# A change to a kernel

A Trainium2 kernel in Tile. Each change is traced through the code before it is run; then its result is given, and at the end why.

## The inputs

From the reference program:

~~~python
D_MODEL = 1024
BATCH = 1
SEQ = 1024
DEPTH = 1
CHUNK = 64
Q_BLOCK = 128
D_MIX = D_MODEL
DIFF_HEADS = 4
DIFF_QK_DIM = 64
DIFF_V_DIM = 2 * DIFF_QK_DIM
DIFF_WIDTH = DIFF_HEADS * DIFF_V_DIM
MLA_HEADS = 4
MLA_Q_RANK = 256
MLA_KV_RANK = 128
MLA_NOPE_DIM = 128
MLA_ROPE_DIM = 64
MLA_QK_DIM = MLA_NOPE_DIM + MLA_ROPE_DIM
MLA_V_DIM = 128
MLA_WIDTH = MLA_HEADS * MLA_V_DIM
ROPE_THETA = 10000.0
REL_BUCKETS = 32
REL_MAX_DIST = 128
RMS_EPS = 1e-6
NEG_INF = -1e30
COL_DIFF_Q = DIFF_HEADS * 2 * DIFF_QK_DIM
COL_DIFF_K = DIFF_HEADS * 2 * DIFF_QK_DIM
COL_DIFF_V = DIFF_WIDTH
COL_MLA_CQ = MLA_Q_RANK
COL_MLA_CKV = MLA_KV_RANK
COL_MLA_KR = MLA_ROPE_DIM
COL_GATE = D_MIX
IN_COLS = COL_DIFF_Q + COL_DIFF_K + COL_DIFF_V + COL_MLA_CQ + COL_MLA_CKV + COL_MLA_KR + COL_GATE
kernel_name = "hybrid_diffattn_mla_parallel_heads"
_drawn_inputs = setup_inputs
def setup_inputs(seed: int = 0) -> dict:
    key = jax.random.key(seed)
    ks = jax.random.split(key, 24)
    f32 = jnp.float32
    nrm = lambda k, shape, s: jax.random.normal(k, shape, f32) * s
    gain = lambda k, shape: 1.0 + 0.1 * jax.random.normal(k, shape, f32)
    x = jax.random.normal(ks[0], (BATCH, SEQ, D_MODEL), f32)
    c = jax.random.normal(ks[1], (BATCH, D_MODEL), f32)
    offset = jax.random.randint(ks[2], (BATCH, 1), 0, 1024, dtype=jnp.int32) * CHUNK
    positions = (offset + jnp.arange(SEQ, dtype=jnp.int32)[None, :]).astype(jnp.int32)
    return {
        "x": x,
        "c": c,
        "positions": positions,
        "rel_bias": nrm(ks[3], (REL_BUCKETS, DIFF_HEADS), 0.5),
        "ada_w": nrm(ks[4], (DEPTH, D_MODEL, 3 * D_MODEL), 0.5 * D_MODEL ** -0.5),
        "ada_b": nrm(ks[5], (DEPTH, 3 * D_MODEL), 0.02),
        "norm_g": gain(ks[6], (DEPTH, D_MODEL)),
        "w_in": nrm(ks[7], (DEPTH, D_MODEL, IN_COLS), D_MODEL ** -0.5),
        "diff_q_norm": gain(ks[8], (DEPTH, DIFF_QK_DIM)),
        "diff_k_norm": gain(ks[9], (DEPTH, DIFF_QK_DIM)),
        "diff_lambda": nrm(ks[10], (DEPTH, 4, DIFF_QK_DIM), 0.1),
        "diff_sub_norm": gain(ks[11], (DEPTH, DIFF_V_DIM)),
        "mla_q_a_norm": gain(ks[12], (DEPTH, MLA_Q_RANK)),
        "mla_kv_a_norm": gain(ks[13], (DEPTH, MLA_KV_RANK)),
        "w_uq": nrm(ks[14], (DEPTH, MLA_Q_RANK, MLA_HEADS * MLA_QK_DIM), MLA_Q_RANK ** -0.5),
        "w_uk": nrm(ks[15], (DEPTH, MLA_KV_RANK, MLA_HEADS * MLA_NOPE_DIM), MLA_KV_RANK ** -0.5),
        "w_uv": nrm(ks[16], (DEPTH, MLA_KV_RANK, MLA_HEADS * MLA_V_DIM), MLA_KV_RANK ** -0.5),
        "mla_q_norm": gain(ks[17], (DEPTH, MLA_QK_DIM)),
        "mla_k_norm": gain(ks[18], (DEPTH, MLA_QK_DIM)),
        "w_out": nrm(ks[19], (DEPTH, D_MIX, D_MODEL), D_MIX ** -0.5),
    }
def setup_inputs(seed=0):
    import zlib
    import numpy as np
    out = dict(_drawn_inputs(seed))
    spreads = {}
    factors = {'rel_bias': 3.541,
     'ada_b': 5.018,
     'norm_g': 4.028,
     'diff_q_norm': 8.0,
     'diff_k_norm': 8.0,
     'diff_lambda': 8.0,
     'diff_sub_norm': 4.566,
     'mla_q_a_norm': 8.0,
     'mla_kv_a_norm': 8.0,
     'w_uq': 4.119,
     'w_uk': 4.461,
     'mla_q_norm': 8.0,
     'mla_k_norm': 8.0}
    for name, (base, spread) in spreads.items():
        noise = np.random.default_rng([zlib.crc32(name.encode()), seed]).standard_normal(out[name].shape)
        drawn = base * np.exp(spread * noise) if base else spread * noise
        out[name] = __import__('jax').numpy.asarray(drawn.astype(out[name].dtype))
    for name, factor in factors.items():
        out[name] = (out[name] * factor).astype(out[name].dtype)
    return out
~~~

## The kernel

This version passes the check below. Parts that the changes do not touch are left out, as marked.

~~~python
import math
from contextlib import ExitStack
import concourse.bass as bass
import concourse.tile as tile
from concourse import mybir
from concourse.masks import make_identity
F32 = mybir.dt.float32
F32R = mybir.dt.float32r
I32 = mybir.dt.int32
AF = mybir.ActivationFunctionType
ALU = mybir.AluOpType
AX = mybir.AxisListType
PSUM = bass.MemoryType.PSUM
DRAM = bass.MemoryType.DRAM
P = 128
S = 1024
D = 1024
NT = S // P
KT = D // P
EPS = 1e-6
BIG = 2.0 ** 100
MAGIC = 12582912.0
THRESH = (1, 2, 3, 4, 5, 6, 7, 8, 12, 16, 23, 32, 46, 64, 91)
LAM_INIT = 0.8 - 0.6 * math.exp(-0.3 * 0)
CQ, CKV = 256, 128
COL_DQ, COL_DK, COL_DV, COL_MLA, COL_G = 0, 512, 1024, 1536, 1984
INV_2PI_LIMBS = 6
W1 = 7
MID = 4
BANKS = {"a": 2, "b": 3, "c": 2, "t": 1}
GMIN = -88.0
FIRST = "acactc"
FILL = (1, 1, 1, 1, 1, 1, 1, 1, 1, 1, 0, 0)
STAGES = {"st": 2, "mst": 3}
EVAC = 300
WRAW = 5
W_LONG, W_ALL = 3, 8
PARTIAL = 2
ORDER = (12, 13, 14, 16, 15, 17, 18, 19)
M0_LOAD = 10
BIAS_AT = 4
BIAS_BUFS = 2
GAINS = 4
class Fused:
    def __init__(self, ctx, tc, ins, out, general, tagname, flag=None):
        self.flag = flag
        self.ctx, self.tc, self.nc = ctx, tc, tc.nc
        self.i, self.out = ins, out
        self.general = general
        self.pre = tagname
    def pool(self, ctx, name, bufs=1, **kw):
        return ctx.enter_context(self.tc.tile_pool(name=self.pre + name, bufs=bufs, **kw))
    def mm3(self, out, wh, wl, xh, xl, start, stop):
        t = self.nc.tensor
        t.matmul(out, wh, xh, start=start, stop=False)
        t.matmul(out, wh, xl, start=False, stop=False)
        t.matmul(out, wl, xh, start=False, stop=stop)
    def rstd(self, out, ss, scale, pool, tag="rs"):
        a, v = self.nc.scalar.activation, self.nc.vector
        n = out.shape[1]
        x = pool.tile([P, 8], F32, name="rsx", tag=f"{tag}vx", bufs=6)[:, :n]
        t = pool.tile([P, 8], F32, name="rst", tag=f"{tag}vt", bufs=6)[:, :n]
# ... lines 63 to 71 left out
    def act_tables(self):
        self.tc.keep_in_program_order(self.nc.scalar.preload_act_table_set("natural_log_exp_and_others"))
    def constants(self):
        nc, i = self.nc, self.i
        c = self.c = self.pool(self.ctx, "const")
        self.eps_t = c.tile([P, 1], F32, name="eps_t")
        nc.vector.memset(self.eps_t, EPS)
        self.ident_r, self.ones_r = (c.tile([P, P], F32R, name=n) for n in ("ident_r", "ones_r"))
        self.ident, self.ones = (t.bitcast(F32) for t in (self.ident_r, self.ones_r))
    def load_rows(self, d, rows, srcs):
        r = 0
        for src in srcs:
            m = src.shape[1] // P
            d(rows[r : r + m], src.rearrange("o (k p) -> (o k) p", p=P))
            r += m
    def columns(self, out, rows):
        n = rows.shape[0]
        t = self.bank("t", "cols")
        self.nc.tensor.transpose(t[:, 0:n], rows, self.ident[0:n, 0:n])
        self.nc.vector.tensor_copy(out, t[:, 0:n])
    def scratch(self, tag):
        return self.tmp.tile([P, 512], F32, name="scr", tag=tag, bufs=STAGES[tag])
    def load_gains(self, t):
        i = self.i
        d = self.nc.sync.dma_start
        self.gains = t
        srcs = [i["mla_q_a_norm"], i["mla_kv_a_norm"], i["diff_sub_norm"], i["mla_q_norm"][:, 0:P], i["mla_k_norm"][:, 0:P]]
        self.load_rows(d, t[0:6, 768:896], srcs)
        for j, src in enumerate((i["diff_q_norm"], i["diff_k_norm"], i["mla_q_norm"][:, P:], i["mla_k_norm"][:, P:])):
            d(t[:, 64 * j : 64 * j + 64], src.to_broadcast([P, 64]))
        d(t[:, 256:512], i["diff_lambda"].rearrange("o f n -> o (f n)").to_broadcast([P, 256]))
    def gain_products(self):
        nc, c, t = self.nc, self.c, self.gains
        v = nc.vector
        self.gd = c.tile([P, 64], F32, name="gd")
        self.gm = c.tile([P, 64], F32, name="gm")
        cols = c.tile([P, 6], F32, name="cols2")
        self.mqa, self.mkva, self.gsub, self.gmc = cols[:, 0:2], cols[:, 2:3], cols[:, 3:4], cols[:, 4:5]
        self.nlam = c.tile([P, 1], F32, name="nlam")
# ... lines 111 to 126 left out
    def rope_tables(self):
        nc, i, c = self.nc, self.i, self.c
        v = nc.vector
        self.cc = self.tmp.tile([P, NT, 64], F32, name="cc")
        self.sc = self.tmp.tile([P, NT, 64], F32, name="sc")
        parts = [t[:, h * 256 : h * 256 + 256] for t in [self.scratch(tag) for tag in ("mst", "mst", "mst", "st")] for h in range(2)]
        raw = parts.pop()
# ... lines 134 to 145 left out
        def reduce_turns(t):
            v.tensor_scalar(n, t, MAGIC, None, op0=ALU.add)
            v.tensor_scalar(n, n, -MAGIC, None, op0=ALU.add)
            v.tensor_tensor(t, t, n, op=ALU.subtract)
# ... lines 150 to 188 left out
        def series(out, first, last):
            v.tensor_scalar(out, y, (-1.0) ** (last // 2) / math.factorial(last), None, op0=ALU.mult)
            for d in range(last - 2, first, -2):
                stt(out, out, (-1.0) ** (d // 2) / math.factorial(d), y, op0=ALU.add, op1=ALU.mult)
# ... lines 193 to 201 left out
    def prologue(self):
# ... lines 203 to 208 left out
        self.sg_d = spill.tile([8, P, S], F32, name="sg_d")
        self.gate_d = spill.tile([1, D], F32, name="gate_d")
        self.vec_d = spill.tile([2, 4, 512], F32, name="vec_d")
        self.bias_d = spill.tile([2, 4, P, 256], F32, name="bias_d")
        self.md_d = spill.tile([2, 4, P, S], F32, name="md_d")
        self.dk_d, self.dq_d = (spill.tile([8, P, S], F32, name=f"d{n}_d") for n in "kq")
        self.mkp_d, self.mqp_d = (spill.tile([4, P, S], F32, name=f"mp{n}_d") for n in "kq")
        self.mk_d, self.mq_d = (spill.tile([4, P, S], F32, name=f"m{n}_d") for n in "kq")
        self.dv_d, self.mv_d = (spill.tile([4, P, NT, P], F32, name=f"{n}v_d") for n in "dm")
        hp = self.pool(self.hctx, "h")
        xp = self.pool(xctx, "x", side="right")
        ident = xp.tile([P, P], F32, name="ident")
# ... lines 221 to 223 left out
        self.hTh = hp.tile([P, KT, S], F32R, name="hTh")
        xT = [[hp.tile([P, 512], F32, name="xTk", tag="hl", bufs=2 * KT) for _ in range(KT)] for _ in range(2)]
# ... lines 226 to 236 left out
        def load_x(s):
            xt = xp.tile([P, D], F32, name="xt", tag="xt", bufs=NT)
            nc.sync.dma_start(xt, x[:, s, :])
            xs.append(xt)
        def load_ada(k):
            t = xp.tile([P, KT, 2, P], F32, name="ada", tag="ada", bufs=4)
            for h in range(2):
                js = slice(4 * h, 4 * h + 4)
                for g in range(2):
                    nc.sync.dma_start(t[:, js, g, :], ada[:, js, g, k * P : k * P + P])
            adas.append(t)
        self.pctx = ExitStack()
        pt = self.pt = self.pool(self.pctx, "ps0", space=PSUM)
        cols = c.tile([P, 24], F32, name="cols")
        rows = [xp.tile([n, P], F32, name=f"rows{n}") for n in (KT, 3 * KT)]
# ... lines 252 to 254 left out
        sc = self.silu_c = c.tile([P, KT], F32, name="silu_c")
        scz = xp.tile([P, KT, 32], F32, name="scz")
        v.memset(scz, 0.0)
        def silu_columns():
            c_col = c.tile([P, KT], F32, name="c_col")
            self.columns(c_col, rows[0])
            a.activation(sc, c_col, AF.Exp, scale=-1.0)
            v.tensor_scalar(sc, sc, 1.0, None, op0=ALU.add)
            v.reciprocal(sc, sc)
            v.tensor_tensor(sc, sc, c_col, op=ALU.mult)
            v.tensor_copy(scz[:, :, 0], sc)
        ss = c.tile([P, NT], F32, name="ssx")
        rs = c.tile([P, NT], F32, name="rsx")
        self.ab = c.tile([P, KT, 2], F32, name="ab_mod")
        gs = {}
        def gemv(k):
            t = pt.tile([P, 512], F32, name="gv", tag="t", bufs=1)
            for j in range(KT):
                r = slice(32 * (j % 4), 32 * (j % 4) + 32)
                nc.tensor.matmul(t[r, 0:256], scz[:, j], adas[k][:, j].rearrange("p h n -> p (h n)"), start=j < 4, stop=j >= 4)
            gs[k] = xp.tile([P, 2, P], F32, name="gemv", tag="gemv", bufs=2)
            a.copy(gs[k].rearrange("p h n -> p (h n)"), t[:, 0:256])
        def modulation(k):
            g = gs.pop(k)
            m = pt.tile([P, 512], F32, name="mod", tag="t", bufs=1)
            for h in range(2):
                nc.tensor.matmul(m[:, h : h + 1], g[:, h, :], self.ones[:, 0:1], start=True, stop=True)
            ab = self.ab[:, k, :]
            v.tensor_scalar(ab[:, 0:1], m[:, 1:2], adab[:, KT + k : KT + k + 1], 1.0, op0=ALU.add, op1=ALU.add)
            v.tensor_tensor(ab[:, 0:1], ab[:, 0:1], ng[:, k : k + 1], op=ALU.mult)
            v.tensor_tensor(ab[:, 1:2], m[:, 0:1], adab[:, k : k + 1], op=ALU.add)
        def squares(s):
            if s % 2:
                v.tensor_tensor_reduce(
                    out=junk[1], in0=xs[s], in1=xs[s], scale=1.0, scalar=0.0, op0=ALU.mult, op1=ALU.add, accum_out=ss[:, s : s + 1]
                )
            else:
                a.activation(junk[0], xs[s], AF.Square, accum_out=ss[:, s : s + 1])
        def inverse(s, n=2):
            self.rstd(rs[:, s : s + n], ss[:, s : s + n], 1.0 / D, c)
            for j in range(s, s + n):
                v.tensor_scalar(rows_r[:, j % 4], self.ones, rs[:, j : j + 1], None, op0=ALU.mult)
        def spread(b, tag):
            t = bank_for(tag)
            for j in range(4):
                nc.tensor.transpose(t[:, j * P : j * P + P], rows_r[:, j], self.ident)
            v.tensor_copy(rbc[b], t)
        def bank_for(tag):
            return pt.tile([P, 512], F32, name="xT", tag=tag, bufs=BANKS[tag])
        def transposed(b, j, k, t):
            nc.tensor.transpose(t[:, j * P : j * P + P], xs[4 * b + j][:, k * P : k * P + P], self.ident)
        def copied(b, k, t, act=False):
            if act:
                a.copy(xT[b][k], t)
            else:
                v.tensor_copy(xT[b][k], t)
        def modulated(b, k, src=None):
            h32 = xp.tile([P, 512], F32, name="h32", tag="h32", bufs=3)
            sl = slice(512 * b, 512 * b + 512)
            scale, shift = self.ab[:, k, 0:1], self.ab[:, k, 1:2]
            v.scalar_tensor_tensor(h32, xT[b][k] if src is None else src, scale, rbc[b], op0=ALU.mult, op1=ALU.mult)
            a.activation(self.hTh[:, k, sl], h32, AF.Identity, bias=shift)
            self.hTl[b].append(hp.tile([P, 512], F32R, name="hTl", tag="hl", bufs=2 * KT))
            v.scalar_tensor_tensor(self.hTl[b][k], h32, shift, self.hTh[:, k, sl].bitcast(F32), op0=ALU.add, op1=ALU.subtract)
        acc = {}
        def step(k, tiles, between={}):
            n = unit[2]
            hi, lo = unit[0][k], unit[1][k]
            for m, s in enumerate(tiles):
                if m in between:
                    between[m]()
                if k == 0:
                    tag = "aaccbbb"[s]
                    acc[s] = pt.tile([P, 512], F32, name="u1", tag=tag, bufs=BANKS[tag])
# ... lines 329 to 337 left out
        def load(k):
            load_ada(k)
            raws[k] = self.fetch_rows(COL_MLA, k, 448)
# ... lines 341 to 347 left out
        E = mybir.EngineType
        junk = [xp.tile([P, D], F32, name="junk", tag=f"junk{x}") for x in range(2)]
        rows_r = xp.tile([P, 4, P], F32, name="rows_r")
        rbc = [xp.tile([P, 512], F32, name=f"rbc{b}") for b in range(2)]
        split = lambda k: self.split_rows(unit, raws.pop(k), True)
        with self.tc.manual_schedule(engines={E.PE, E.DVE, E.Activation, E.Pool}):
            banks = [bank_for(t) for t in "aaccbb"]
            def turned(b, j, ks):
                for k in ks:
                    transposed(b, j, k, banks[k])
# ... lines 358 to 444 left out
    def bank(self, tag, name):
        return self.pt.tile([P, 512], F32, name=name, tag=tag, bufs=BANKS[tag])
    def fetch_rows(self, col, k, n):
        w = self.i["w_in"][0].rearrange("(k p) n -> p k n", p=P)
        raw = self.wp.tile([P, 512], F32, name="wraw", tag="wraw", bufs=WRAW)[:, :n]
        self.nc.sync.dma_start(raw, w[:, k, col : col + n])
        return raw
    def weight_pair(self):
        pool, bufs = (self.wp, W_LONG) if self.wn % W_ALL < W_LONG else (self.w2, W_ALL - W_LONG)
        self.wn += 1
        return [pool.tile([P, 512], F32R, name=f"w{x}", tag=f"w{x}", bufs=bufs) for x in "hl"]
    def split_rows(self, unit, raw, pool):
        nc = self.nc
        hi, lo, n = unit
        h, l = (t[:, :n] for t in self.weight_pair())
        nc.scalar.copy(h, raw)
        (nc.gpsimd if pool else nc.vector).tensor_tensor(l, raw, h.bitcast(F32), op=ALU.subtract)
        hi.append(h)
        lo.append(l)
    def load_unit(self, col, n):
        unit = [], [], n
        for k in range(KT):
            self.split_rows(unit, self.fetch_rows(col, k, n), k % 2)
        return unit
    def unit_mm(self, acc, s, k, unit):
        hi, lo, n = unit
        sl = slice(s * P, s * P + P)
        self.mm3(acc[:, :n], self.hTh[:, k, sl], self.hTl[s // 4][k][:, (s % 4) * P : (s % 4) * P + P], hi[k][:, :n], lo[k][:, :n], k == 0, k == KT - 1)
    def evac_qk(self, ps, s, dst, gain):
        nc, v, tmp = self.nc, self.nc.vector, self.tmp
        sq = tmp.tile([P, 512], F32, name="sq", tag="sq", bufs=2)
        nc.scalar.activation(sq, ps, AF.Square)
        ss = tmp.tile([P, 8], F32, name="ss", tag="ss", bufs=6)
        v.tensor_reduce(ss, sq.rearrange("p (g n) -> p g n", g=8), axis=AX.X, op=ALU.add)
        r = tmp.tile([P, 8], F32, name="r", tag="r", bufs=6)
        self.rstd(r, ss, 1.0 / 64, tmp)
        x = tmp.tile([P, 8, 64], F32, name="xn", tag="xn", bufs=2)
# ... lines 482 to 484 left out
        xx = tmp.tile([P, 8, 2, 64], F32R, name="xx", tag="xx", bufs=2)
        nc.scalar.copy(xx[:, :, 0], x)
        v.tensor_tensor(xx[:, :, 1], x, xx[:, :, 0].bitcast(F32), op=ALU.subtract)
        def transpose():
            for b in range(2):
                t = self.pt.tile([P, 4, P], F32R, name="kt", tag="t", bufs=1)
                for j in range(4):
                    nc.tensor.transpose(t[:, j, :], xx[:, 4 * b + j].rearrange("p x n -> p (x n)"), self.ident_r)
                self.spill(dst, 4 * b, s, t, a=b == 0)
        return transpose
    def spill(self, dst, h0, s, t, a=True, scale=None, tag="st"):
        nc = self.nc
        st = self.tmp.tile([P, 4, P], F32, name="st", tag=tag, bufs=STAGES[tag])
        src = t.bitcast(F32)
        if scale is not None:
            nc.scalar.activation(st, src, AF.Identity, scale=scale)
        elif a:
            nc.scalar.copy(st, src)
        else:
            nc.vector.tensor_copy(st, src)
        nc.sync.dma_start(dst[h0 : h0 + 4].rearrange("h p t -> p h t")[:, :, s * P : s * P + P], st)
    def evac_v(self, t, s, dst, a):
        st = self.tmp.tile([P, 512], F32, name="vst", tag="vst", bufs=2)
        if a:
            self.nc.scalar.copy(st, t)
        else:
            self.nc.vector.tensor_copy(st, t)
        self.nc.sync.dma_start(dst.rearrange("h p s n -> p h s n")[:, :, s, :], st.rearrange("p (h n) -> p h n", h=4))
    def mla_evac(self, t, s):
        lat = self.lat[s] = self.tmp.tile([P, 448], F32, name="lat", tag="lat", bufs=NT)
        if s % 2 == 0:
            self.nc.scalar.copy(lat, t[:, 0:448])
        else:
            self.nc.vector.tensor_copy(lat, t[:, 0:448])
    def mla_latent(self, s):
        v, a, tmp, lat = self.nc.vector, self.nc.scalar, self.tmp, self.lat[s]
        sq = tmp.tile([P, 512], F32, name="sq", tag="sq", bufs=2)
        ss = tmp.tile([P, 8], F32, name="ss", tag="ss", bufs=6)
        r = tmp.tile([P, 8], F32, name="r", tag="r", bufs=6)
        a.activation(sq[:, 0:CQ], lat[:, 0:CQ], AF.Square, accum_out=ss[:, 0:1])
        a.activation(sq[:, CQ:384], lat[:, CQ:384], AF.Square, accum_out=ss[:, 1:2])
        v.tensor_scalar(ss[:, 0:1], ss[:, 0:1], CKV / CQ, None, op0=ALU.mult)
        self.rstd(r[:, 0:2], ss[:, 0:2], 1.0 / CKV, tmp)
        v.tensor_scalar(lat[:, 0:CQ], lat[:, 0:CQ], r[:, 0:1], None, op0=ALU.mult)
        v.tensor_scalar(lat[:, CQ:384], lat[:, CQ:384], r[:, 1:2], None, op0=ALU.mult)
    def mla_weights(self):
        nc, v, a, i, tmp = self.nc, self.nc.vector, self.nc.scalar, self.i, self.tmp
        def load(src, n, g, nm):
            hi = tmp.tile([P, n], F32R, name=f"{nm}h")
            lo = tmp.tile([P, n], F32R, name=f"{nm}l")
            w = n if n <= 512 else n // 2
            for c0 in range(0, n, w):
                sl = slice(c0, c0 + w)
                raw = self.wp.tile([P, 512], F32, name="wraw", tag="wraw", bufs=WRAW)[:, :w]
                nc.sync.dma_start(raw, src[:, sl])
                a.activation(hi[:, sl], raw, AF.Identity, scale=g)
                v.scalar_tensor_tensor(lo[:, sl], raw, g, hi[:, sl].bitcast(F32), op0=ALU.mult, op1=ALU.subtract)
            return hi, lo
        uq = i["w_uq"][0].rearrange("(k p) n -> p k n", p=P)
# ... lines 544 to 546 left out
    def rope(self, out, src, nh, s):
        g = self.nc.gpsimd
        t = self.tmp.tile([P, 4, 64], F32, name="rt", tag="rt", bufs=1)[:, :nh, :]
        bc = lambda x: x.unsqueeze(1).to_broadcast([P, nh, x.shape[-1]])
        g.tensor_tensor(t[:, :, 0:32], src[:, :, 32:64], bc(self.sc[:, s, 0:32]), op=ALU.mult)
        g.tensor_tensor(t[:, :, 32:64], src[:, :, 0:32], bc(self.sc[:, s, 32:64]), op=ALU.mult)
        g.tensor_tensor(out, src, bc(self.cc[:, s, :]), op=ALU.mult)
        g.tensor_tensor(out, out, t, op=ALU.add)
    def split(self, hi, lo, src):
        g = self.nc.gpsimd
        g.tensor_scalar(hi, src, 1.0, 0.0, op0=ALU.mult, op1=ALU.add)
        g.tensor_tensor(lo, src, hi.bitcast(F32), op=ALU.subtract)
    def mla_tile(self, s):
        nc, v, a, tmp, pt = self.nc, self.nc.vector, self.nc.scalar, self.tmp, self.pt
        lat = self.lat.pop(s)
        kpe = tmp.tile([P, 1, 64], F32, name="kpe", tag="kpe", bufs=1)
        self.rope(kpe, lat[:, 384:448].unsqueeze(1), 1, s)
        kps = tmp.tile([P, 1], F32, name="kps", tag="kps", bufs=4)
        sq = tmp.tile([P, 512], F32, name="sq", tag="msq", bufs=2)
        a.activation(sq[:, 0:64], kpe[:, 0, :], AF.Square, accum_out=kps)
        nc.gpsimd.tensor_tensor(kpe[:, 0, :], kpe[:, 0, :], self.gm, op=ALU.mult)
        t = pt.tile([P, 3, P], F32, name="ct", tag="b", bufs=3)
        for j in range(3):
            nc.tensor.transpose(t[:, j, :], lat[:, j * P : j * P + P], self.ident)
        ch = tmp.tile([P, 3, P], F32R, name="ch", tag="ch", bufs=1)
        cl = tmp.tile([P, 3, P], F32R, name="cl", tag="cl", bufs=1)
# ... lines 573 to 575 left out
        kn = pt.tile([P, 4, P], F32, name="kn", tag="b", bufs=3)
        self.mm3(kn.rearrange("p h n -> p (h n)"), ch[:, 2], cl[:, 2], *self.wk, True, True)
        ksq = tmp.tile([P, 4, P], F32, name="ksq", tag="msq", bufs=2)
        a.activation(ksq, kn, AF.Square)
        kss = tmp.tile([P, 4], F32, name="kss", tag="kss", bufs=4)
        v.tensor_reduce(kss, ksq, axis=AX.X, op=ALU.add)
        v.tensor_scalar(kss, kss, kps[:, 0:1], None, op0=ALU.add)
        kr = tmp.tile([P, 4], F32, name="krs", tag="krs", bufs=4)
        self.rstd(kr, kss, 1.0 / 192, tmp, "mrs")
        kf = tmp.tile([P, 4, P], F32, name="kf", tag="kf", bufs=1)
        v.tensor_tensor(kf, kn, kr.unsqueeze(2).to_broadcast([P, 4, P]), op=ALU.mult)
        kp = tmp.tile([P, 4, 64], F32, name="kp", tag="kp", bufs=1)
# ... lines 588 to 590 left out
        kk = tmp.tile([P, 4, 2, 64], F32R, name="kk", tag="kk", bufs=1)
        self.split(kk[:, :, 0], kk[:, :, 1], kp)
        vv = pt.tile([P, 512], F32, name="vv", tag="b", bufs=3)
        self.mm3(vv, ch[:, 2], cl[:, 2], *self.wv, True, True)
        self.evac_v(vv, s, self.mv_d, True)
        qn = tmp.tile([P, 4, P], F32, name="qn", tag="qn", bufs=1)
        qp = tmp.tile([P, 4, 64], F32, name="qp", tag="qp", bufs=1)
        for b in range(2):
            qq = pt.tile([P, 2, 192], F32, name="qu", tag="b", bufs=3)
# ... lines 600 to 603 left out
            qsq = tmp.tile([P, 2, 192], F32, name="qsq", tag="msq", bufs=2)
            a.activation(qsq, qq, AF.Square)
            qss = tmp.tile([P, 2], F32, name="qss", tag="qss", bufs=4)
            v.tensor_reduce(qss, qsq, axis=AX.X, op=ALU.add)
            qr = tmp.tile([P, 2], F32, name="qrs", tag="qrs", bufs=4)
# ... lines 609 to 613 left out
        qk = tmp.tile([P, 4, 2, 64], F32R, name="qk", tag="qk", bufs=1)
        self.split(qk[:, :, 0], qk[:, :, 1], qp)
        yield
        for dst, src, gain in ((self.mk_d, kf, self.gmc[:, 0:1]), (self.mq_d, qn, None)):
            t = pt.tile([P, 4, P], F32, name="kqt", tag="b", bufs=3)
# ... lines 619 to 622 left out
        for dst, src in ((self.mkp_d, kk), (self.mqp_d, qk)):
            t = pt.tile([P, 4, P], F32R, name="kqp", tag="b", bufs=3)
# ... lines 625 to 627 left out
    def projections(self):
# ... lines 629 to 631 left out
        tiles = [self.mla_tile(s) for s in range(NT)]
# ... lines 633 to 643 left out
        def token_unit(unit, evac, gate=None):
            for s in range(NT):
                t = self.bank("ac"[s % 2], "u")
                for k in range(KT):
                    self.unit_mm(t, s, k, unit)
                with self.tc.high_priority(offset=EVAC):
                    late.append(evac(t, s))
                if len(late) > 1:
                    fn = late.pop(0)
                    if fn is not None:
                        fn()
                for step in mla.pop(0):
                    next(step, None)
                if gate is not None:
                    next(gate, None)
                count[0] += 1
# ... lines 660 to 664 left out
        token_unit(self.load_unit(COL_DV, 512), lambda t, s: self.evac_v(t, s, self.dv_d, s % 2 == 0), gate)
        self.tctx.close()
        self.w2ctx.close()
    def gate_weights(self, h):
        nc = self.nc
        w = self.i["w_in"][0].rearrange("(k p) n -> p k n", p=P)
        col = COL_G + h * P
        out = []
        for b in range(2):
            raw = self.wp.tile([P, 4, P], F32, name="wraw", tag="wraw", bufs=WRAW)
            nc.sync.dma_start(raw, w[:, 4 * b : 4 * b + 4, col : col + P])
            self.wn -= self.wn % W_ALL if self.wn % W_ALL >= W_LONG else 0
            hi, lo = (t.rearrange("p (k n) -> p k n", k=4) for t in self.weight_pair())
            nc.scalar.copy(hi, raw)
            (nc.vector if b else nc.gpsimd).tensor_tensor(lo, raw, hi.bitcast(F32), op=ALU.subtract)
            out.append((hi, lo))
        return out
    def gate_tile(self, unit, h, q, tag):
# ... lines 683 to 689 left out
        st = self.wp.tile([P, 512], F32, name="sgt", tag="wraw", bufs=WRAW)
# ... lines 691 to 696 left out
    def output_gate(self):
# ... lines 698 to 700 left out
        for q in range(2):
            cs = slice(2 * D + q * 512, 2 * D + q * 512 + 512)
            g = self.tmp.tile([P, 512], F32, name="gsum", tag="gsum", bufs=2)
# ... lines 704 to 706 left out
            for k in range(KT):
                t = self.wp.tile([P, 512], F32, name="adag", tag="wraw", bufs=WRAW)
# ... lines 709 to 718 left out
    def bias_steps(self):
        if self.general:
            return
        nc, v, i, tmp = self.nc, self.nc.vector, self.i, self.tmp
        tile = lambda: tmp.tile([P, 512], F32, name="bias", tag="bias", bufs=BIAS_BUFS)
        small = lambda n, dt=F32: tmp.tile([n, P], dt, name="small", tag="small", bufs=6)
# ... lines 725 to 757 left out
    def load_split(self, src, hi, lo, pool=None, eng=None):
        pool, tag = (pool, "oraw") if pool else (self.m0, "raw")
        raw = pool.tile([P, 512], F32, name="raw", tag=tag, bufs=2)
        self.nc.sync.dma_start(raw, src)
        self.nc.scalar.copy(hi, raw)
        (eng or self.nc.gpsimd).tensor_tensor(lo, raw, hi.bitcast(F32), op=ALU.subtract)
    def load_v(self, pool, tag, src):
        n = src.shape[1]
        vh, vl = (pool.tile([P, n, P], F32R, name=f"v{x}", tag=tag, bufs=2) for x in "hl")
        for q in range(n // 4):
            part = lambda t: t[:, 4 * q : 4 * q + 4].rearrange("p s n -> p (s n)")
            self.load_split(part(src), part(vh), part(vl))
        return [(vh[:, j], vl[:, j]) for j in range(n)]
    def diff_operands(self, h):
# ... lines 772 to 774 left out
        if not self.general:
            b = dp.tile([P, 2, 256], F32, name="bias", tag="bias", bufs=2)
# ... lines 777 to 780 left out
        for half in range(2):
            q = dp.tile([P, 2, 2, 512], F32, name=f"dq{half}", tag="dq", bufs=2)
# ... lines 783 to 785 left out
            if half == 0:
                for c in range(2):
                    k = dp.tile([P, S], F32, name=f"dk{c}", tag="dk", bufs=4)
# ... lines 789 to 791 left out
    def mla_operands(self, h, half):
# ... lines 793 to 795 left out
        kh, kl = (pool.tile([P, 512], F32R, name=f"mk{x}", tag="mk", bufs=3) for x in "hl")
        kp = pool.tile([P, 512], F32, name="mkp", tag="mk", bufs=3)
        q = pool.tile([P, 2, 512], F32R, name="mq", tag="mq", bufs=2)
        qp = pool.tile([P, 2, 512], F32, name="mqp", tag="mq", bufs=2)
# ... lines 800 to 806 left out
    def mla_values(self, h, half):
        return self.load_v(self.mp if half else self.m0, "mv", self.mv_d[h][:, 4 * half : 4 * half + 4])
    def scores(self, passes, extra, gtile, p, mx, sm, whole):
        nc = self.nc
        klen = p.shape[1]
        if not self.general and not extra:
            nc.gpsimd.memset(p[0:64, klen - 64 :], BIG)
        if self.general:
            chunks = [(0, 512), (512, 512)]
        elif klen <= 512:
# ... lines 817 to 820 left out
        for c0, n in chunks:
# ... lines 822 to 825 left out
            for j, (q, k) in enumerate(ops):
                self.last_mm = nc.tensor.matmul(lg[:, :w], q, k, start=j == 0, stop=j == len(ops) - 1 and not add)
            for j, m in enumerate(add):
                w = min(n, 256)
                self.last_mm = nc.tensor.matmul(lg[:, n - w : n], self.ident_r, m[:, 256 - w : 256], start=False, stop=j == len(add) - 1)
            o = p[:, c0 : c0 + n]
            if c0:
                yield
            if self.general:
                nc.vector.tensor_tensor(o, lg[:, :n], gtile[:, c0 : c0 + n], op=ALU.add)
            else:
                m = n if extra or c0 + n < klen else n - 64
                nc.vector.tensor_scalar(
                    o[:, :m], lg[:, :m], 1.0, mx if c0 else None, op0=ALU.mult, op1=ALU.min, accum_out=mx
                )
                if m < n:
# ... lines 842 to 844 left out
                    )
        if self.general:
            nc.vector.tensor_reduce(mx, p, axis=AX.X, op=ALU.min)
        nc.scalar.activation(p, p, AF.Exp, bias=mx, scale=-1.0, accum_out=sm)
        yield
    def ptile(self, c, pr, klen):
        if self.general:
            t = self.dp.tile([P, S], F32, name=f"p{c}", tag=f"p{c}", bufs=2 - c)
        elif c:
            t = self.dp.tile([P, S], F32, name="p1", tag="p1", bufs=2)
        else:
            t = self.dp.tile([P, (pr % 2 + 3) * 256], F32, name="p0", tag=f"p0_{pr % 2}", bufs=2)
        return t[:, :klen]
    def mla_ptile(self, pr, klen):
        if self.general:
            t = self.mp.tile([P, S], F32, name="p0", tag="p0", bufs=2)
        else:
            t = (self.mp if pr > 1 else self.m0).tile([P, (pr + 1) * 256], F32, name="p0", tag=f"p0_{pr}", bufs=2)
        return t[:, :klen]
    def general_tile(self, row, i, pool):
        if not self.general:
            return None
        t = pool.tile([P, S], F32, name="gt", tag="gt", bufs=1)
        self.nc.sync.dma_start(t, self.gen_d[row, i])
        return t
    def output(self, pr, ptiles, vals, done):
        nc = self.nc
        acc = None
        def products(b):
            for j in (2 * b, 2 * b + 1):
                self.mm3(acc, *vals[j], *out[j], j == 0, j == nkb - 1)
        nkb = NT if self.general else 2 * pr + 2
        out = {}
        for b in range(nkb // 2):
            t = self.bank("a", "pt")
            if b == nkb // 2 - 1 and not self.general:
                order = [None, (2 * b + 1, 1), (2 * b, 0), (2 * b, 1)]
                h, l = self.last
                lo = P
                out[2 * b + 1] = (h[:, 0:256], l[:, 0:256])
                out[2 * b] = (h[:, 256:512], l[:, 256:512])
            else:
                order = [(2 * b, 0), (2 * b, 1), (2 * b + 1, 0), (2 * b + 1, 1)]
                h = self.ap.tile([P, 512], F32R, name="pTh", tag="pTh", bufs=3)
                l = self.ap.tile([P, 512], F32R, name="pTl", tag="pTl", bufs=3)
                lo = 0
                out[2 * b] = (h[:, 0:256], l[:, 0:256])
                out[2 * b + 1] = (h[:, 256:512], l[:, 256:512])
            for j, e in enumerate(order):
                if e is not None:
                    nc.tensor.transpose(t[:, j * P : j * P + P], ptiles[e[1]][:, e[0] * P : e[0] * P + P], self.ident)
            nc.scalar.copy(h[:, lo:512], t[:, lo:512])
# ... lines 897 to 906 left out
    def diff_probs(self, opnd, h, pr, ptiles):
        nc, v, ap = self.nc, self.nc.vector, self.ap
        kT, qT, bias = opnd
        for j in range(2):
            i = 2 * pr + j
            klen = S if self.general else (i + 1) * P
            mx = ap.tile([P, 2], F32, name="mx", tag="mx", bufs=6)
            sm = ap.tile([P, 2], F32, name="sm", tag="sm", bufs=6)
# ... lines 915 to 927 left out
    def diff_out(self, vv, h, pr, ptiles):
        return self.output(pr, ptiles, vv, lambda acc: self.diff_done(acc, h, pr))
    def diff_done(self, acc, h, pr):
        o = self.dp.tile([P, 256], F32, name="o", tag="o", bufs=3)
        self.nc.scalar.copy(o, acc)
        hi = self.dp.tile([P, 256], F32R, name="sqd", tag="sqd", bufs=2)
        lo = self.dp.tile([P, 256], F32R, name="sql", tag="sql", bufs=1)
        self.nc.scalar.activation(hi, o, AF.Square)
        g = self.nc.gpsimd
        sq = self.dp.tile([P, 256], F32, name="sq", tag="sq", bufs=1)
        g.tensor_tensor(sq, o, o, op=ALU.mult)
        g.tensor_tensor(lo, sq, hi.bitcast(F32), op=ALU.subtract)
        self.norm = lambda: self.diff_norm(h, pr, o, hi, lo)
    def diff_norm(self, h, pr, o, hi, lo):
        nc, v, a = self.nc, self.nc.vector, self.nc.scalar
        sl = slice(pr * 256, pr * 256 + 256)
        sg = self.dp.tile([P, 256], F32, name="sgs", tag="sgs", bufs=1)
# ... lines 945 to 958 left out
    def mla_probs(self, opnd, h, pr, ptiles):
        nc, v, ap = self.nc, self.nc.vector, self.ap
        for j in range(2):
            i = 2 * pr + j
            klen = S if self.general else (i + 1) * P
            mx = ap.tile([P, 2], F32, name="mx", tag="mx", bufs=6)
            sm = ap.tile([P, 2], F32, name="sm", tag="sm", bufs=6)
            sl = slice(i % 4 * P, i % 4 * P + P)
            q, qp = opnd[i // 4][3:]
            def passes(c0, w):
                kh, kl, kp = (t[:, c0 % 512 : c0 % 512 + w] for t in opnd[c0 // 512][:3])
                return [(q[:, 0, sl], kh), (q[:, 0, sl], kl), (q[:, 1, sl], kh), (qp[:, 0, sl], kp), (qp[:, 1, sl], kp)]
# ... lines 971 to 975 left out
    def mla_out(self, vv, h, pr, ptiles):
        sl = slice(pr * 256, pr * 256 + 256)
        gate = self.sg[h][:, sl]
        return self.output(pr, ptiles, vv, lambda acc: self.nc.vector.tensor_tensor(gate, acc, gate, op=ALU.mult))
    def mixing(self):
        nc, v, a, i = self.nc, self.nc.vector, self.nc.scalar, self.i
        ap = self.ap = self.pool(self.rctx, "att", side="right")
        dctx = ExitStack()
        self.m0 = self.pool(self.rctx, "mla0", side="right")
        dp = self.dp = self.pool(dctx, "diff", side="right")
        units = {0: self.gate_weights(0)}
        zf = dp.tile([P, 256], F32, name="zf", tag="sqd", bufs=2)[:, 0:P]
        v.memset(zf, 0.0)
        self.last = tuple(ap.tile([P, 512], F32R, name=f"last{x}") for x in "hl")
# ... lines 990 to 999 left out
        def gate(tag="t"):
            h, q = gates.pop(0)
            if q == 0 and h < 7:
                units[h + 1] = self.gate_weights(h + 1)
            yield from self.gate_tile(units[h], h, q, tag)
        def load_sg(h):
            self.sg[h] = (rp if h else mp).tile([P, S], F32, name=f"sg{h}")
            nc.sync.dma_start(self.sg[h], self.sg_d[4 + h])
        def pair(pool, tag, n, bufs):
            return tuple(pool.tile([P, n], F32R, name=f"{tag}{x}", tag=tag, bufs=bufs) for x in "hl")
        def load_wout(j, q):
            wo[j, q] = pair(rp if q else mp, "wo", 512, 8)
            self.load_split(i["w_out"][0][j * P : j * P + P, q * 512 : q * 512 + 512], *wo[j, q], pool=mp)
        def products(acc, s, q, heads, first, last, cols=slice(0, 512)):
            sl = slice(s * P, s * P + P)
            for j in heads:
                (oh, ol), (wh, wl) = mixed[j], wo[j, q]
                self.mm3(acc[:, cols], oh[:, sl], ol[:, sl], wh[:, cols], wl[:, cols], j == first, j == last)
        def partial():
            if todo:
                s, q = todo.pop(0)
                acc = self.bank("t", "o")
                for j in range(4):
                    products(acc, s, q, [j], 0, 3)
                    yield
                sl = slice(q * 512, q * 512 + 512)
                res[s, q] = rp.tile([P, 512], F32, name=f"res{s}{q}")
                v.tensor_tensor(res[s, q], acc, og[:, sl], op=ALU.mult)
        def add_input(s, q):
            t = self.m0.tile([P, 512], F32, name="x", tag="raw", bufs=2)
            nc.sync.dma_start(t, x[:, s, q * 512 : q * 512 + 512])
            nc.gpsimd.tensor_tensor(res[s, q], res[s, q], t, op=ALU.add)
        def finish(acc, s, q, cols=slice(0, 512)):
            sl = slice(q * 512 + cols.start, q * 512 + cols.stop)
            t = rp.tile([P, 512], F32, name="yt", tag="yt", bufs=2)[:, cols]
            r = res[s, q][:, cols]
            v.tensor_tensor(t, acc[:, cols], og[:, sl], op=ALU.mult)
            v.tensor_tensor(r, t, r, op=ALU.add)
            nc.sync.dma_start(y[:, s, sl], r)
        def split_mixed(h, sl):
            hi, lo = mixed[4 + h]
            a.copy(hi[:, sl], self.sg[h][:, sl])
            v.tensor_tensor(lo[:, sl], self.sg[h][:, sl], hi[:, sl].bitcast(F32), op=ALU.subtract)
        steps = [(k, h, pr) for k in "dm" for h in range(4) for pr in range(4)]
        steps[-4:] = steps[:-5:-1]
        if not self.general:
            steps[12:20] = [steps[n] for n in ORDER]
        last_d = max(n for n, s in enumerate(steps) if s[0] == "d")
        first_m = min(n for n, s in enumerate(steps) if s[0] == "m")
        pending, order = [], ExitStack()
        self.norm = None
        def weave(*streams):
            parts = []
            for x, st in enumerate(streams):
                pieces = max(st[0], 1)
                parts += [((y + 0.5) / pieces, x) for y in range(pieces)]
            for _, x in sorted(parts):
                next(streams[x][1], None)
            for st in streams:
                for _ in st[1]:
                    pass
        def result(k, h, pr, p):
            yield from (self.diff_out if k == "d" else self.mla_out)(vals[k], h, pr, p)
            if pr == (0 if k == "m" and h == 3 else 3) and h < 3:
                if k == "d":
                    vals[k] = self.load_v(dp, "dv", self.dv_d[h + 1])
                else:
                    vals[k] = self.mla_values(h + 1, 0) + self.mla_values(h + 1, 1)
                    load_sg(h + 1)
            if k == "m" and h == 3:
                split_mixed(3, slice(pr * 256, pr * 256 + 256))
        def outputs(norm, todo):
            if norm is not None:
                norm()
                yield
            for p in todo:
                yield from result(*p)
        def chain(gens):
            for g in gens:
                yield from g
        for n in range(len(steps) + 2):
            if n == M0_LOAD:
                with self.tc.issue_after(self.last_load.ins):
                    opnds["m", 0] = [self.mla_operands(0, 0)]
                    vals["m"] = self.mla_values(0, 0)
            if n == 12:
                self.wctx.close()
                self.hctx.close()
                mp = self.mp = self.pool(self.rctx, "mla")
                opnds["m", 0].append(self.mla_operands(0, 1))
                vals["m"] += self.mla_values(0, 1)
                load_sg(0)
            streams = []
            if n == 0:
                for tag in FIRST:
                    for _ in gate(tag):
                        pass
                if not self.general:
                    pass
            if n == len(steps):
                order.close()
            if n < len(steps):
                k, h, pr = steps[n]
                if (k, h) not in opnds:
                    opnds[k, h] = self.diff_operands(h) if k == "d" else [self.mla_operands(h, x) for x in range(2)]
                p = []
                pending.append((k, h, pr, p))
                wide = 2 if self.general or pr > 1 else 1
                streams.append((2 * wide * (2 if k == "d" else 1), (self.diff_probs if k == "d" else self.mla_probs)(opnds[k, h], h, pr, p)))
            if n == 15:
                og = mp.tile([P, D], F32, name="gate")
                nc.sync.dma_start(og, self.gate_d.to_broadcast([P, D]))
                for j in range(4):
                    load_wout(j, 0)
            lag = 0 if self.general or n >= len(steps) else 1 if n < first_m else 2
            ready = [pending.pop(0) for _ in range(max(len(pending) - lag, 0))]
            norm, self.norm = self.norm, None
            if self.general:
                weave(*streams)
                streams = []
            streams.append((sum(NT if self.general else 2 * x[2] + 2 for x in ready) + (norm is not None), outputs(norm, ready)))
            fill, more = [], False
            if n < 12:
                fill = [gate() for _ in range(FILL[n])]
            elif "r" in vals and todo:
                fill = [partial() for _ in range(PARTIAL)]
                more = True
            streams.append((len(fill) * (4 if more else KT), chain(fill)))
            weave(*streams)
            if n == 0 and self.flag is not None:
                position_flag(nc, i, self.flag, dp.tile([P, 512], F32, name="pos", tag="p1", bufs=2), self.bank("c", "pf"), self.ones)
            if norm is not None and n > last_d and self.norm is None and all(p[0] == "m" for p in pending) and "r" not in vals:
                vals["r"] = True
                dctx.close()
                rp = self.pool(self.rctx, "res", side="right")
                raw = [[rp.tile([P, S], F32, name="mixd", tag="mix", bufs=8) for _ in range(2)] for _ in range(4)]
                for ts in (slice(768, 1024), slice(256, 768), slice(0, 256),):
                    for j in range(4):
                        for m in range(2):
                            nc.sync.dma_start(raw[j][m][:, ts], self.md_d[m, j][:, ts])
                for j in range(4):
                    mixed[j] = [t.bitcast(F32R) for t in raw[j]]
                for j in range(4):
                    load_wout(j, 1)
            if more:
                if len(todo) in (0, 8):
                    for j in range(4):
                        load_wout(4 + j, 0 if todo else 1)
                if not todo:
                    for j in range(4):
                        mixed[4 + j] = pair(rp, "mix", S, 8)
# ... lines 1151 to 1158 left out
        for n, (g, q) in enumerate(groups):
# ... lines 1160 to 1164 left out
            for s, acc in zip(g, accs):
                last = n == 3 and s == g[-1]
                for cols in (slice(0, 256), slice(256, 512)) if last else (slice(0, 512),):
# ... lines 1168 to 1171 left out
                    finish(acc, s, q, cols)
        self.rctx.close()
        self.pctx.close()
    def general_tiles(self):
        nc, v, i = self.nc, self.nc.vector, self.i
        dctx = self.ctx
        dp = self.pool(dctx, "gd", space=DRAM)
        self.gen_d = dp.tile([5, NT, P, S], F32, name="gen_d")
        with ExitStack() as ctx:
            tp = self.pool(ctx, "gen")
            pos = i["positions"]
            ki = tp.tile([P, S], I32, name="ki")
            nc.sync.dma_start(ki, pos.to_broadcast([P, S]))
            qi = tp.tile([P, NT], I32, name="qi")
            nc.sync.dma_start(qi, pos.rearrange("o (t p) -> p (o t)", p=P))
            rb = tp.tile([P, P], F32, name="rb")
            nc.sync.dma_start(rb, i["rel_bias"].rearrange("b h -> (b h)").unsqueeze(0).to_broadcast([P, P]))
            def limbs(src, shape, nm):
                out = []
                for j, (sh, msk) in enumerate(((12, None), (None, 4095), (6, 63))):
                    t = tp.tile(shape, I32, name=f"{nm}t", tag=f"{nm}t")
                    if sh is not None:
                        v.tensor_scalar(t, src, sh, None, op0=ALU.arith_shift_right)
                        if msk is not None:
                            v.tensor_scalar(t, t, msk, None, op0=ALU.bitwise_and)
                    else:
                        v.tensor_scalar(t, src, msk, None, op0=ALU.bitwise_and)
                    f = tp.tile(shape, F32, name=f"{nm}{j}")
# ... lines 1200 to 1204 left out
            for t in range(NT):
                dh = tp.tile([P, S], F32, name="dh", tag="dh", bufs=2)
                rel = tp.tile([P, S], F32, name="rel", tag="rel", bufs=2)
                v.tensor_scalar(dh, kh, qh[:, t : t + 1], None, op0=ALU.subtract)
                v.tensor_scalar(rel, kc, qc[:, t : t + 1], None, op0=ALU.subtract)
                mask = tp.tile([P, S], F32, name="mask", tag="mask", bufs=2)
# ... lines 1211 to 1215 left out
                n = tp.tile([P, S], F32, name="n", tag="n", bufs=2)
                v.scalar_tensor_tensor(n, rel, -1.0, rel, op0=ALU.mult, op1=ALU.max)
                bk = tp.tile([P, S], F32, name="bk", tag="bk", bufs=2)
# ... lines 1219 to 1221 left out
                for h in range(4):
                    b = tp.tile([P, S], F32, name="b", tag="b", bufs=2)
                    for k in range(32):
                        if k == 16:
                            continue
                        one = tp.tile([P, S], F32, name="one", tag="one", bufs=2)
# ... lines 1228 to 1233 left out
    def run(self):
        self.constants()
        if self.general:
            self.general_tiles()
        self.prologue()
        self.projections()
        self.mixing()
def position_flag(nc, ins, flag, tile, ps, ones):
    v = nc.vector
    used = 0
    def part(n, dtype=F32):
        nonlocal used
        used += n
        return tile[:, used - n : used].bitcast(dtype)
    posi = part(NT, I32)
    nc.gpsimd.dma_start(posi, ins["positions"].rearrange("o (t p) -> p (o t)", p=P))
    p0i = part(1, I32)
    nc.gpsimd.dma_start(p0i, ins["positions"][0:1, 0:1].to_broadcast([P, 1]))
    pos = part(NT)
    p0 = part(1)
    v.tensor_copy(pos, posi)
    v.tensor_copy(p0, p0i)
    ii = part(NT, I32)
    nc.gpsimd.iota(ii, pattern=[[P, NT]], base=0, channel_multiplier=1)
    fi = part(NT)
    v.tensor_copy(fi, ii)
    bad = part(NT + 3)
    v.tensor_scalar(pos, pos, p0[:, 0:1], None, op0=ALU.subtract)
    v.tensor_tensor(bad[:, 0:NT], pos, fi, op=ALU.not_equal)
    v.tensor_scalar(bad[:, NT : NT + 1], p0, 0.0, None, op0=ALU.is_lt)
    v.tensor_scalar(bad[:, NT + 1 : NT + 2], p0, 131072.0, None, op0=ALU.is_gt)
    q = part(1)
    r = part(1)
    v.tensor_scalar(q, p0, 1.0 / 64, None, op0=ALU.mult)
    v.tensor_scalar(r, q, MAGIC, None, op0=ALU.add)
    v.tensor_scalar(r, r, -MAGIC, None, op0=ALU.add)
    v.tensor_tensor(bad[:, NT + 2 : NT + 3], q, r, op=ALU.not_equal)
    tot = part(1)
    v.tensor_reduce(tot, bad, axis=AX.X, op=ALU.add)
    nc.tensor.matmul(ps[:, 0:1], ones, tot, start=True, stop=True)
    f = part(1)[0:1]
    v.tensor_scalar(f, ps[0:1, 0:1], 0.0, None, op0=ALU.is_gt)
    v.tensor_copy(flag, f)
def hybrid_layer(tc, ins, out, mode="both"):
    with ExitStack() as ctx:
        nc = tc.nc
        flag = ctx.enter_context(tc.tile_pool(name="flag", bufs=1)).tile([1, 1], I32, name="flag") if mode == "both" else None
        if mode in ("both", "fast"):
            with ExitStack() as c1:
                Fused(c1, tc, ins, out, False, "f_", flag).run()
        if mode == "general":
            with ExitStack() as c1:
                Fused(c1, tc, ins, out, True, "g_").run()
        if mode == "both":
            r = nc.values_load(flag[0:1, 0:1], min_val=0, max_val=1)
            with tc.If(r > 0):
                with ExitStack() as c2:
                    Fused(c2, tc, ins, out, True, "g_").run()
_INS = [
# ... lines 1293 to 1295 left out
def _constants():
    import numpy as np
    cst = np.zeros((P, 704), np.float32)
    for j in range(511):
        rel = j - 255
        n = abs(rel)
        b = sum(n >= t for t in THRESH) + (16 if rel > 0 else 0)
        cst[b, j] -= 1.0
        cst[15, j] += 1.0
    cst[np.arange(P), 512 + P - 1 - np.arange(P)] = 1.0
    cst[:, 640:672] = (10000.0 ** (-np.arange(32) / 32.0)).astype(np.float32)
    return cst
def kernel(**inputs):
# ... lines 1309 to 1313 left out
    for name in _INS:
        a = _np.ascontiguousarray(inputs[name])
        arrays[f"in_{name}_dram"] = a
        args[name] = nc.dram_tensor(f"in_{name}_dram", a.shape, mybir.dt.from_np(a.dtype), kind="ExternalInput").ap()
    a = _constants()
    arrays["in_cst_dram"] = a
    args["cst"] = nc.dram_tensor("in_cst_dram", a.shape, F32, kind="ExternalInput").ap()
    out = nc.dram_tensor("out_0_dram", (1, S, D), F32, kind="ExternalOutput").ap()
    with tile.TileContext(nc, schedule_with_timeline_sim=True) as tc:
        hybrid_layer(tc, args, out)
    r = _run(nc, [arrays], core_ids=[0])
    return r.results[0]["out_0_dram"]
~~~

## The check

Each version is built for the chip and then run in the instruction-level simulator with its race detector on. The run must end, and the outputs must be finite and agree with the reference within bounds. A version can fail by a data race, a semaphore race, a deadlock, NaN or inf, wrong values, a read of memory that it has not written, or a refusal by the build. The simulator fills memory that was never written with NaN and refuses most reads of bytes that still belong to an earlier tile. Tile gives a tile its slot at its first write; tiles of one tag take their slots in the order in which the code first writes them, while other ready work may be reordered; a deadlock over slots is found when the kernel is built.

## Change 1, to the kernel above

~~~diff
--- before.py
+++ after.py
@@ -672,7 +672,7 @@
         out = []
         for b in range(2):
             raw = self.wp.tile([P, 4, P], F32, name="wraw", tag="wraw", bufs=WRAW)
-            nc.sync.dma_start(raw, w[:, 4 * b : 4 * b + 4, col : col + P])
+            nc.scalar.dma_start(raw, w[:, 4 * b : 4 * b + 4, col : col + P])
             self.wn -= self.wn % W_ALL if self.wn % W_ALL >= W_LONG else 0
             hi, lo = (t.rearrange("p (k n) -> p k n", k=4) for t in self.weight_pair())
             nc.scalar.copy(hi, raw)
@@ -1046,7 +1046,7 @@
             steps[12:20] = [steps[n] for n in ORDER]
         last_d = max(n for n, s in enumerate(steps) if s[0] == "d")
         first_m = min(n for n, s in enumerate(steps) if s[0] == "m")
-        pending, order = [], ExitStack()
+        pending = []
         self.norm = None
         def weave(*streams):
             parts = []
@@ -1094,10 +1094,6 @@
                 for tag in FIRST:
                     for _ in gate(tag):
                         pass
-                if not self.general:
-                    pass
-            if n == len(steps):
-                order.close()
             if n < len(steps):
                 k, h, pr = steps[n]
                 if (k, h) not in opnds:
@@ -1125,7 +1121,11 @@
                 fill = [partial() for _ in range(PARTIAL)]
                 more = True
             streams.append((len(fill) * (4 if more else KT), chain(fill)))
-            weave(*streams)
+            if self.general or n >= len(steps):
+                weave(*streams)
+            else:
+                with self.tc.manual_schedule(engines={mybir.EngineType.PE}):
+                    weave(*streams)
             if n == 0 and self.flag is not None:
                 position_flag(nc, i, self.flag, dp.tile([P, 512], F32, name="pos", tag="p1", bufs=2), self.bank("c", "pf"), self.ones)
             if norm is not None and n > last_d and self.norm is None and all(p[0] == "m" for p in pending) and "r" not in vals:
~~~

### Trace

1. The diff by hunk.
 - `gate_weights`: the load of `raw` (pool `wp`, tag `wraw`, 5 slots, [P, 4, P] fp32) moves from `nc.sync` to `nc.scalar`.
 - `pending, order = [], ExitStack()` loses `order`.
 - The `if not self.general: pass` stub and `order.close()` at `n == len(steps)` go.
 - `weave(*streams)` for non-general `n < len(steps)` now runs inside `manual_schedule(engines={mybir.EngineType.PE})`. This touches every PE instruction of scores, outputs, norm, gate and partial sums, hence the PSUM tags `a` (2), `b` (3), `c` (2), `t` (1), and whatever those instructions depend on.

2. The DMA on the ACT queue. Is it legal? The source and destination are both fp32, it is a plain copy with no cast, DRAM to SBUF. The Trainium skill's DMA page gives plain copies to SP or ACT alike (HWDGE). The reader `nc.scalar.copy(hi, raw)` sits on the same engine, and issue order there is not completion. Tile, however, tracks the write-read dependency on `raw` and puts the wait in itself. The per-engine descriptor count is tiny: 512 runs of 512 bytes over 16 engines, far under 65,535. No fault.

3. Slots of `wraw` and of the weight pairs. `gate_weights(h+1)` is called at the start of `gate(h,0)`. Head h holds two pairs and h+1 wants two, with W_LONG = 3 slots. The second pair of h+1 therefore waits until `gate(h,1)` has finished with the first pair of h. Its PE readers are the matmuls of `gate(h+1,0)`, which come later in the code than `gate(h,1)`. Keeping PE in code order agrees with this; the ACT copy and the DVE subtraction behind it are delayed, and neither ACT nor DVE is among the ordered engines. The new ACT DMA of `raw` waits for a `wraw` slot freed by the last accesses to an earlier tile of that tag. It closes.

4. The removed `order`. The printed code enters no context into it, so `order.close()` closed nothing. No wait leaves with it.

5. The PE order itself. Before the change, when a tile had no free slot, the scheduler could let other ready PE work go first. Inside the new block PE follows the code. The question is whether some PE instruction waits, directly or through DVE, on a slot that is freed only by a PE instruction later in the code. That needs the tags walked one by one.

6. The diff steps. `p0_{pr % 2}` has 2 slots, and each step makes two tiles (output indexes `ptiles[e[1]]` with 0 and 1). With lag 1, step n's output is emitted at n+1 and the parity returns at n+2: freed earlier in code order. `dq`, `dk` and `dv` are reloaded after the last user of the previous head. At n = 15 the lag becomes 2: steps[12:20] is reordered by ORDER, so first_m = 15 and last_d = 16. Step 14 is (d,3,2) and step 16 is (d,3,3), of different parity. These close.

7. `sqd`, `sql`, `sq`: `diff_done` writes them, and `norm` reads them at the front of the next outputs stream, ahead of the next `diff_done`. Which bank `diff_norm` takes is left out, so it is not judged.

8. The MLA steps. `mla_ptile` gives tag `p0_{pr}` with `bufs=2`, and a step makes two tiles, so one step fills both slots of its pr. For h = 0 to 2 the prs run 0..3, so a pr normally returns four steps later, while the output lags two. That is safe in the middle, for instance (m,1,3) at 23 and (m,2,3) at 27.

9. The end of the list. `steps[-4:] = steps[:-5:-1]` reverses the last head: step 28 is (m,3,3), 29 is (m,3,2), 30 is (m,3,1), 31 is (m,3,0). Step 27 is (m,2,3). So steps 27 and 28 both use `p0_3`, back to back, and step 27's two tiles hold both slots.

10. When are step 27's tiles freed? The lag is 2 for `n >= first_m`. At n = 27 pending is [25, 26, 27] and ready is [25]. At n = 28 ready is [26]. At n = 29 ready is [27]. The transposes that read step 27's `ptiles` are thus in the weave of n = 29, spread over `b` = 0..3 of nkb = 8. The last group (b = 3) still reads `ptiles[0]` (order holds `(2 * b, 0)`) and `ptiles[1]`.

11. What does n = 28 need? Its scores have klen 896 for i = 6 and 1024 for i = 7. A PSUM bank holds 512 fp32, so each takes at least two `lg` tiles: four in all. No `lg` is released before its `tensor_scalar(o[:, :m], lg[:, :m], ...)`, which writes `o = p[:, c0 : c0 + n]`. The first write of that `p` (this one, or the memset before it) needs a `p0_3` slot, and so waits for the transposes at n = 29.

12. Can PE get past n = 28 without those releases? The tag of `lg` is in left-out lines. The banks are 2 + 3 + 2 + 1. `pt` in `output` uses `a`, `partial` uses `t`, so `lg` has 3 banks under `b`, or 2 under `c`. With three, the fourth `lg` matmul of step 28 must wait for the first `lg`, which waits for DVE, which waits for the `p0_3` slot, which waits for transposes that PE reaches only after that matmul.

13. Might PE mix `b` and `c`, giving more banks? Step 29 (i = 4 and 5, klen 640 and 768) adds at least two more `lg` tiles per j. Its scores stream has 4 pieces, at 0.125, 0.375 and so on, against the output's 8 pieces, so the b = 3 transposes fall after most of these. At least seven `lg` tiles would have to sit unreleased, more than `b` and `c` together hold, and `acc` needs a bank as well. The same holds if only the order within each block is kept: step 29's `lg` tiles come after step 28's in their tag, and the b = 3 transposes come after them inside their own block.

14. Why the earlier version ran: PE was free there, so the transposes of step 27 could go ahead of step 28's blocked scores. Steps 29 to 31 use `p0_2`, `p0_1`, `p0_0`, last used by steps 26, 25, 24, whose outputs come at 28, 27, 26: all before. Only 27/28 collides.

15. Remaining places: `position_flag` and the `load_wout` calls lie outside the block, and `wo` and `mix` slots are freed by partial sums already emitted. No second fault.

16. Weighing. The ACT load and the removed stack are harmless. The PE order makes a cycle through `p0_3` and the score banks at n = 28 that does not depend on timing: the forecast is that the build finds a deadlock over slots. What remains uncertain is the unseen tag of `lg` and how strictly the ordering holds.

Verdict before the run: it deadlocks (chance of passing: 12 in 100).

### Result

The version deadlocked.

~~~text
DeadlockException: Deadlock detected!
Tile p0_7495 (needed by I-7496, InstMemset from kernel.py::813) is waiting for a slot of tag 'p0_3' of pool 'f_mla' (bufs=2); all of that tag's slots are held by p0_7320, p0_7373.
Tile lg_7548 (needed by I-7549, InstMatmult from kernel.py::827) is waiting for a slot of tag 'b' of pool 'f_ps0' (bufs=3); all of that tag's slots are held by lg_7497, lg_7504, lg_7541.
Tile o_8106 (needed by I-8155, InstMatmult from kernel.py::55) is waiting for a slot of tag 't' of pool 'f_ps0' (bufs=1); all of that tag's slots are held by o_7970.
Tile vh_7690 (needed by I-7694, InstTensorCopy from kernel.py::762) is waiting for a slot of tag 'mv' of pool 'f_mla0' (bufs=2); all of that tag's slots are held by vh_7204, vl_7205.
Tile x_7705 (needed by I-7706, InstDMACopy from kernel.py::1030) is waiting for a slot of tag 'raw' of pool 'f_mla0' (bufs=2); all of that tag's slots are held by raw_7692, raw_7698.
Tile vh_7696 (needed by I-7700, InstTensorCopy from kernel.py::762) is waiting for a slot of tag 'mv' of pool 'f_mla' (bufs=2); all of that tag's slots are held by vh_7210, vl_7211.
If the tiles on a line above must be live at the same time, raise bufs= for their tag or give some of them another tag.
  line 1322, in kernel: with tile.TileContext(nc, schedule_with_timeline_sim=True) as tc:
~~~

## Trying a fix

Steps 9 to 13 found it: `p0_7495` of step 28 waits on `p0_7320` and `p0_7373`; `lg_7548` needs a fourth `b` bank. PE must be free to bring the transposes of n = 29 forward, so the order must end before the reversed last head.

~~~diff
--- before.py
+++ after.py
@@ -1122,5 +1122,5 @@
                 more = True
             streams.append((len(fill) * (4 if more else KT), chain(fill)))
-            if self.general or n >= len(steps):
+            if self.general or n >= len(steps) - 4:
                 weave(*streams)
             else:
~~~

Steps 28 to 31 get back the free PE order with which the kernel passed, so the transposes of step 27 can overtake the blocked scores and free `p0_3`. Steps 0 to 27 stay ordered; the message names no needed tile before `p0_7495`, so PE likely got through them. No slot count or space changes. The risk left is a race or a tail deadlock that the first fault hid, from ordered blocks followed by free ones; it weighs little. Chance of passing: 90 in 100.

The patched version passed the check.

The run confirms that ending the PE order before step 28 breaks the cycle; the patched version was not run on a chip. It cures the fault and gives up the ordering of steps 28 to 31, a part of the change. "so the order must end before the reversed last head" is too strong: `steps[-4:] = steps[:-5:-1]` is also a printed place where the collision could be mended. The ACT load stays and passed with the rest.

## Why change 1 failed

A PE order is safe only if no slot that a PE instruction in it waits for, directly or through another engine, is freed only by work that depends on PE work later in that order. The rule rests on the code and the message: a score tile is released by a write into `p`, and that write needs a slot freed by transposes which the ordered PE reaches only after further score matmuls. In the passing kernel the bare `weave(*streams)` let ready transposes go first.

On a chip. The build stops while the instructions are being ordered, so no program exists and nothing reaches a chip.

The trace in hindsight. Two steps are wrong in a detail that does not touch the verdict. Step 7 lets `norm` read `sq`, but `diff_norm` gets only `o`, `hi` and `lo`; `sq` is read inside `diff_done`. Step 1 says every PE instruction of gate and outputs, but the gates of `FIRST` and the outputs from n = 32 on run outside the block. Steps 9 to 12 decided it; recounted, their indices, lag and klens hold. The tag of `lg` rested on left-out lines; the message settles it as `b` with 3 slots, so step 13's mixing of `b` and `c` was not needed. How strictly the ordering binds from one block to the next is not settled: o_7970, numbered after lg_7548, already holds its slot, so some later PE work did pass the blocked matmul, and step 13 forecasts the deadlock either way. Steps 7 and 15 leaned on left-out lines; the message names nothing of theirs as a cause. The trace named no second fault, and the patched version, which keeps the ACT load, showed none.

To carry over. When an engine is put in code order, look for a tag whose full slots are wanted again before the code reaches the readers that free them, and ask whether that engine has to wait for the new tile on its way to those readers: here a reversed tail with lag 2 made (m,2,3) and (m,3,3) neighbours on `p0_3`.
